# A change to a kernel

A Trainium2 kernel in Tile. Each change is traced through the code before it is run; then its result is given, and at the end why.

## The inputs

From the reference program:

~~~python
D_MODEL = 1024
BATCH = 1
SEQ = 256
DEPTH = 2
MEM_LEN = 256
LRU_WIDTH = D_MODEL // 2
LRU_BLOCKS = 8
LRU_BLOCK_DIM = LRU_WIDTH // LRU_BLOCKS
LRU_CONV = 4
LRU_C = 8.0
NSA_HEADS = 8
NSA_KV_HEADS = 2
HEAD_DIM = 64
CMP_LEN = 32
CMP_STRIDE = 16
CMP_HIDDEN = 128
SEL_BLOCK = 64
SEL_TOP = 16
WINDOW = 512
NSA_QBLOCK = 64
ROPE_THETA = 500000.0
ROT_DIM = HEAD_DIM // 4
SC_WIDTH = D_MODEL
SC_CONV = 3
XA_HEADS = 4
XA_HEAD_DIM = D_MODEL // XA_HEADS
N_GROUPS = 4
EXPERTS_PER_GROUP = 4
N_EXPERTS = N_GROUPS * EXPERTS_PER_GROUP
TOP_K = 2
D_EXPERT = D_MODEL // 2
EPS = 1e-6
NEG = -1e30
FORCE = 1e9
N_EVEN = (DEPTH + 1) // 2
N_ODD = DEPTH // 2
MIX_WIDTH = LRU_WIDTH + NSA_HEADS * HEAD_DIM
EVEN_SPLITS = (LRU_WIDTH, LRU_WIDTH, NSA_HEADS * HEAD_DIM) + (NSA_KV_HEADS * HEAD_DIM,) * 6 + (NSA_HEADS * 3,)
EVEN_PROJ = int(sum(EVEN_SPLITS))
EVEN_OFFSETS = tuple(int(o) for o in np.cumsum(EVEN_SPLITS)[:-1])
kernel_name = 'hybrid_rglru_nsa_shortconv_hmoe'
~~~

The reference program's inputs, by name, type and shape:

~~~text
x: float32 [1, 256, 1024]
mem: float32 [1, 256, 1024]
positions: int32 [1, 256]
norm_mix: float32 [2, 1024]
norm_xattn: float32 [2, 1024]
norm_mem: float32 [2, 1024]
norm_ffn: float32 [2, 1024]
norm_final: float32 [1024]
even_w_in: float32 [1, 1024, 2328]
even_w_out: float32 [1, 1024, 1024]
lru_conv_w: float32 [1, 4, 512]
lru_conv_b: float32 [1, 512]
lru_w_r: float32 [1, 8, 64, 64]
lru_b_r: float32 [1, 512]
lru_w_i: float32 [1, 8, 64, 64]
lru_b_i: float32 [1, 512]
lru_lambda: float32 [1, 512]
nsa_cmp_pos_k: float32 [1, 32, 64]
nsa_cmp_w1_k: float32 [1, 2048, 128]
nsa_cmp_w2_k: float32 [1, 128, 64]
nsa_cmp_pos_v: float32 [1, 32, 64]
nsa_cmp_w1_v: float32 [1, 2048, 128]
nsa_cmp_w2_v: float32 [1, 128, 64]
odd_w_in: float32 [1, 1024, 3072]
odd_conv_w: float32 [1, 3, 1024]
odd_w_out: float32 [1, 1024, 1024]
xa_wq: float32 [2, 1024, 1024]
xa_wk: float32 [2, 1024, 1024]
xa_wv: float32 [2, 1024, 1024]
xa_wo: float32 [2, 1024, 1024]
moe_w_group: float32 [2, 1024, 4]
moe_b_group: float32 [2, 4]
moe_w_expert: float32 [2, 1024, 16]
moe_b_expert: float32 [2, 16]
moe_w_gate: float32 [2, 16, 1024, 512]
moe_w_up: float32 [2, 16, 1024, 512]
moe_w_down: float32 [2, 16, 512, 1024]
~~~

## The kernel

This version passes the check below. Parts that the changes do not touch are left out, as marked.

~~~python
from contextlib import ExitStack, nullcontext
import numpy as np
import concourse.bass as bass
import concourse.tile as tile
from concourse import mybir
from concourse._compat import with_exitstack
F32 = mybir.dt.float32
F32R = mybir.dt.float32r
BF16 = mybir.dt.bfloat16
F16 = mybir.dt.float16
I32 = mybir.dt.int32
AF = mybir.ActivationFunctionType
ALU = mybir.AluOpType
AX = mybir.AxisListType
PSUM = bass.MemoryType.PSUM
D = 1024
T = 256
TT = 2
J = 8
NEG = -1e30
EPS = 1e-6
NE = 16
DE = 512
CAP = 64
NX = 7
SCALE = 1024.0
BREAK = 4
ROWS_PAIRS = 6
C_GELU = 0.7978845608028654
A_GELU = 0.044715
def bits(v, n):
    m, e = np.frexp(v)
    return float(np.ldexp(np.floor(np.ldexp(m, n)), int(e) - n))
def pieces(v, n, count):
    out = []
    for _ in range(count - 1):
        p = bits(v, n)
        out.append(p)
        v -= p
    out.append(float(np.float32(v)))
    return out
TWO_PI = pieces(6.283185307179586476925286766559, 10, 5)
INV_FREQ = [float(v) for v in (500000.0 ** (-np.arange(8) / 8.0)).astype(np.float32)]
@with_exitstack
def hybrid_trunk_kernel(ctx: ExitStack, tc: tile.TileContext, x, mem, positions, norm_mix, norm_xattn,
                        norm_mem, norm_ffn, norm_final, even_w_in, even_w_out, lru_conv_w, lru_conv_b,
                        lru_w_r, lru_b_r, lru_w_i, lru_b_i, lru_lambda, nsa_cmp_pos_k, nsa_cmp_w1_k,
                        nsa_cmp_w2_k, nsa_cmp_pos_v, nsa_cmp_w1_v, nsa_cmp_w2_v, odd_w_in, odd_conv_w,
                        odd_w_out, xa_wq, xa_wk, xa_wv, xa_wo, moe_w_group, moe_b_group, moe_w_expert,
                        moe_b_expert, moe_w_gate, moe_w_up, moe_w_down, out):
    nc = tc.nc
    V, S, P, G = nc.vector, nc.scalar, nc.tensor, nc.gpsimd
    const = ctx.enter_context(tc.tile_pool(name="const", bufs=1))
    act8 = ctx.enter_context(tc.tile_pool(name="act8", bufs=4))
    kvp = ctx.enter_context(tc.tile_pool(name="kvp", bufs=1))
    spl = ctx.enter_context(tc.tile_pool(name="spl", bufs=3))
    sm = ctx.enter_context(tc.tile_pool(name="sm", bufs=2))
    wpool = ctx.enter_context(tc.tile_pool(name="wpool", bufs=6))
    psum = {t: ctx.enter_context(tc.tile_pool(name="ps" + t, bufs=n, space=PSUM))
            for t, n in (("A", 3), ("B", 2), ("C", 2), ("O", 1))}
    mctx = ExitStack()
    mix = mctx.enter_context(tc.tile_pool(name="mix", bufs=1))
    def bank(tag, name="ps"):
        return psum[tag].tile([128, 512], F32, tag=tag, name=name + tag)
    def busy(w, src, n):
        ps = bank("O", "busy")
        for _ in range(n):
            P.matmul(ps[:, 0:src.free_size()], w, src, start=True, stop=True)
    def b8(name, dt=F32):
        return act8.tile([128, 2048], dt, tag="b8", name=name)
    def x8(shape, name, dt=F32):
        return extra.tile(shape, dt, tag="x", name=name)
    def first(n=4000):
        return tc.high_priority(offset=n)
    ones_b = const.tile([128, 128], BF16, name="ones_b")
    V.memset(ones_b, 1.0)
    busy(ones_b, ones_b[:, None, :].to_broadcast([128, 4, 128]), 16)
    h = const.tile([128, TT, D], F32, name="h")
    for tt in range(TT):
        nc.sync.dma_start(h[:, tt, :], x[0, tt * 128:(tt + 1) * 128, :])
    jp = mix.tile([128, 128], I32, name="jp")
    G.iota(jp, pattern=[[1, 128]], base=0, channel_multiplier=-1)
    ident = const.tile([128, 128], F32, name="ident")
    V.tensor_scalar(ident, jp, 0.0, None, op0=ALU.is_equal)
    ident_b = mix.tile([128, 128], BF16, name="ident_b")
    V.tensor_copy(ident_b, ident)
    caus_b = mix.tile([128, 128], BF16, name="caus_b")
    V.tensor_scalar(caus_b, jp, 0.0, NEG, op0=ALU.is_gt, op1=ALU.mult)
    upper_b = const.tile([128, 128], BF16, name="upper_b")
    V.tensor_scalar(upper_b, jp, 0.0, None, op0=ALU.is_gt)
    iota64 = const.tile([128, CAP], F32, name="iota64")
    G.iota(iota64, pattern=[[1, CAP]], base=1, channel_multiplier=0, allow_small_or_imprecise_dtypes=True)
    earlier = const.tile([128, 4, 4], F32, name="earlier")
    G.iota(earlier, pattern=[[1, 4], [-1, 4]], base=0, channel_multiplier=0, allow_small_or_imprecise_dtypes=True)
    V.tensor_scalar(earlier, earlier, 0.0, None, op0=ALU.is_gt)
    cm_i = mix.tile([128, TT, 15], F32, name="cm_i")
    G.iota(cm_i, pattern=[[128, TT], [-16, 15]], base=-31, channel_multiplier=1,
           allow_small_or_imprecise_dtypes=True)
    cm01 = mix.tile([128, TT, 15], F32, name="cm01")
    V.tensor_scalar(cm01, cm_i, 0.0, None, op0=ALU.is_ge)
    cmneg = mix.tile([128, TT, 15], F32, name="cmneg")
    V.tensor_scalar(cmneg, cm_i, 0.0, NEG, op0=ALU.is_lt, op1=ALU.mult)
    two_id = const.tile([128, 20], F32, name="two_id")
    V.tensor_add(two_id, ident[:, 0:20], ident[:, 64:84])
    mhalf = const.tile([128, 2], F32, name="mhalf")
    V.memset(mhalf, -0.5)
    side = const.tile([128, 2], F32, name="side")
    G.iota(side, pattern=[[127, 2]], base=-63, channel_multiplier=1, allow_small_or_imprecise_dtypes=True)
    V.tensor_scalar(side[:, 0:1], side[:, 0:1], 0.0, None, op0=ALU.is_le)
    V.tensor_scalar(side[:, 1:2], side[:, 1:2], 127.0, None, op0=ALU.is_gt)
    pnum = const.tile([128, 1], F32, name="pnum")
    G.iota(pnum, pattern=[[0, 1]], base=0, channel_multiplier=1, allow_small_or_imprecise_dtypes=True)
    dram = ctx.enter_context(tc.tile_pool(name="rows_of", bufs=1, space=bass.MemoryType.DRAM))
    Yd = [[dram.tile([2 * T, 512], F32, name=f"yd{l}{nh}") for nh in range(2)] for l in range(2)]
    def clear_rows():
        z = mix.tile([128, 512], F32, name="zero", tag="Pu", bufs=2)
        G.memset(z, 0.0)
        for l in range(2):
            for nh in range(2):
                for c in range(4):
                    nc.gpsimd.dma_start(Yd[l][nh][c * 128:(c + 1) * 128, :], z)
    gains = {}
    def load_gain(nm, src, l):
        t = const.tile([128, J], F32, name=f"{nm}{l}")
        nc.sync.dma_start(t, src[l].rearrange("(p j) -> p j", j=J))
        gains[nm, l] = t
    rows = mix.tile([88, 128], F32, name="rows")
# ... lines 128 to 141 left out
    def load_router(l):
        t = const.tile([128, J, 20], F32, name=f"wr{l}")
        nc.sync.dma_start(t[:, :, 0:4], moe_w_group[l].rearrange("(p j) e -> p j e", j=J))
        nc.sync.dma_start(t[:, :, 4:20], moe_w_expert[l].rearrange("(p j) e -> p j e", j=J))
        wr.append(t)
        b = const.tile([128, 20], F32, name=f"rb{l}")
        nc.sync.dma_start(b[:, 0:4], moe_b_group[l:l + 1, :].broadcast_to([128, 4]))
        nc.sync.dma_start(b[:, 4:20], moe_b_expert[l:l + 1, :].broadcast_to([128, 16]))
        rb.append(b)
        g = gains["ffn", l]
        G.tensor_mul(t, t, g[:, :, None].to_broadcast([128, J, 20]))
        G.tensor_scalar(g, g, 1.0 / SCALE, None, op0=ALU.mult)
    def square_sum(src, acc, eng):
        junk = (sm if eng == "S" else mix).tile([128, 512], BF16, name="junk" + eng, tag="junk" + eng, bufs=1)
        if eng == "S":
            S.activation(junk, src, AF.Square, accum_out=acc)
        else:
            V.scalar_tensor_tensor(junk, src, 1.0, src, op0=ALU.mult, op1=ALU.mult, accum_out=acc)
    def sumsq(src, engs="SV"):
        ss = sm.tile([128, 2, TT], F32, name="ss")
        for tt in range(TT):
            for half in range(2):
                square_sum(src[:, tt, half * 512:(half + 1) * 512], ss[:, half, tt:tt + 1], engs[half])
        return ss
    ss_of_h = []
    def h_add(tt, half, ps, ss=None):
        hs = h[:, tt, half * 512:(half + 1) * 512]
        V.tensor_add(hs, hs, ps)
        if ss is not None:
            square_sum(hs, ss[:, half, tt:tt + 1], "S")
    def new_ss():
        ss = sm.tile([128, 2, TT], F32, name="ss2")
        ss_of_h.append(ss)
        return ss
    def rstd_of(ss):
        ms = sm.tile([128, TT], F32, name="ms")
        V.tensor_add(ms, ss[:, 0, :], ss[:, 1, :])
        V.tensor_scalar(ms, ms, 1.0 / D, EPS, op0=ALU.mult, op1=ALU.add)
        rs = sm.tile([128, TT], F32, name="rs")
        G.tensor_tensor(rs, ms, mhalf, op=ALU.pow)
        return rs
    def halves(t):
        return [t[:, tt, :] for tt in range(TT)]
    def norm_T(src, ss, g, name, xs, tags="BC"):
        rs = rstd_of(ss)
        V.tensor_scalar(xs[0], src[:, 0, :], rs[:, 0:1], None, op0=ALU.mult)
        S.activation(xs[1], src[:, 1, :], AF.Copy, scale=rs[:, 1:2])
        hi = b8(name + "h", F32R).rearrange("p (j t) -> p j t", j=J)
        lo = b8(name + "l", F32R).rearrange("p (j t) -> p j t", j=J)
        s4 = [t.rearrange("p (a j) -> p a j", j=J) for t in xs]
        for jp2 in range(J // 2):
            ps = bank(tags[jp2 % len(tags)], "n").rearrange("p (j t) -> p j t", j=2)
# ... lines 194 to 202 left out
    def wtile(shape, name="w"):
        return wpool.tile(shape, F32, tag="w", name=name)
    def load_cols(w2d, c0, n, jlo, jn):
        t = wtile([128, jn, n])
        nc.sync.dma_start(t, w2d.rearrange("(p j) n -> p j n", j=J)[:, jlo:jlo + jn, c0:c0 + n])
        return t
    def load_blk(w2d, c0, n, klo, kn):
        t = wtile([128, kn, n])
        nc.sync.dma_start(t, w2d.rearrange("(k p) n -> p k n", p=128)[:, klo:klo + kn, c0:c0 + n])
        return t
    def split(t):
        a, n = t.shape[1], t.shape[2]
        hi = spl.tile([128, a, n], F32R, tag="hi", name="hi")
        lo = spl.tile([128, a, n], F32R, tag="lo", name="lo")
        S.copy(hi, t)
        V.tensor_sub(lo, t, hi.bitcast(F32))
        return hi, lo
    def unit_splits(t):
        n = t.shape[2]
        per = 1024 // n
        out = []
        for s0 in range(0, t.shape[1], per):
            hi, lo = split(t[:, s0:s0 + per, :])
            out += [(hi[:, jj], lo[:, jj]) for jj in range(per)]
        return out
    def proj_T(loads, xh, xl, ps):
        for load, k0 in loads:
            parts = unit_splits(load())
            for tt in range(TT):
                sl = slice(tt * 128, (tt + 1) * 128)
                for jj, (hi, lo) in enumerate(parts):
                    k = k0 + jj
                    P.matmul(ps[tt], xh[:, k, sl], hi, start=(k == 0), stop=False)
                    P.matmul(ps[tt], xh[:, k, sl], lo, start=False, stop=False)
                    P.matmul(ps[tt], xl[:, k, sl], hi, start=False, stop=(k == J - 1))
            yield
    def proj_F(loads, xh, xl, ps):
        for load, k0 in loads:
# ... lines 241 to 243 left out
            per = 1024 // t.shape[2]
            groups = [range(len(parts))] if k0 + len(parts) == J else [range(i, i + per) for i in range(0, len(parts), per)]
            for js in groups:
                for b in range(nf // 2):
                    for low in range(2):
                        for f in (2 * b, 2 * b + 1):
                            o, fs = ps[b][:, f % 2, :], slice(f * 128, (f + 1) * 128)
                            for jj in js:
                                (hi, lo), k = parts[jj], k0 + jj
                                if low:
                                    P.matmul(o, lo[:, fs], xh[:, k, :], start=False, stop=(k == J - 1),
                                             skip_group_check=True)
                                else:
                                    P.matmul(o, hi[:, fs], xh[:, k, :], start=(k == 0 and f % 2 == 0), stop=False,
                                             skip_group_check=True)
                                    P.matmul(o, hi[:, fs], xl[:, k, :], start=False, stop=False,
                                             skip_group_check=True)
            yield
    def col_loads(w2d, c0, n=512):
        if n == 256:
            return [(lambda: load_cols(w2d, c0, n, 0, 8), 0)]
        return [(lambda j0=j0: load_cols(w2d, c0, n, j0, 4), j0) for j0 in (0, 4)]
    def blk_loads(w2d, c0):
        return [(lambda k0=k0: load_blk(w2d, c0, 512, k0, 4), k0) for k0 in (0, 4)]
    def gen_F(w2d, c0, n, xh, xl, use):
        ps = [bank("A", "F").rearrange("p (f t) -> p f t", f=2) for _ in range(n // 256)]
        for last, _ in enumerate(proj_F(col_loads(w2d, c0, n), xh, xl, ps)):
            if last == (0 if n == 256 else 1):
                for i, b in enumerate(ps):
                    use(i, b)
            yield
    def gen_T(loads, xh, xl, use):
        ps = [bank("A", "T") for _ in range(TT)]
        for last, _ in enumerate(proj_T(loads, xh, xl, ps)):
            if last == 1:
                for tt in range(TT):
                    use(tt, ps[tt])
            yield
    def run(gen, n=10 ** 6):
        for _ in range(n):
            if next(gen, 0) == 0:
                return
    kv_tiles = {}
    def gen_kv(l):
        m = kvp.tile([128, 2048], F32, tag="VM", name=f"mem{l}").rearrange("p (t d) -> p t d", t=TT)
        for tt in range(TT):
            nc.sync.dma_start(m[:, tt, :], mem[0, tt * 128:(tt + 1) * 128, :])
        mh, ml = norm_T(m, sumsq(m, "SS" if l else "SV"), gains["mem", l], f"m{l}", halves(m), tags="BC" if l else "A")
        yield
        KT = kvp.tile([128, J, T], F32, tag="KT", name="KT")
        for half in range(2):
            def use(i, b):
                S.copy(KT[:, half * 4 + 2 * i:half * 4 + 2 * i + 2, :], b)
            yield from gen_F(xa_wk[l], half * 512, 512, mh, ml, use)
        VM = kvp.tile([128, TT, D], F32, tag="VM", name="VM")
        kv_tiles[l] = KT, VM
        for half in range(2):
            def use(tt, b):
                S.copy(VM[:, tt, half * 512:(half + 1) * 512], b)
            yield from gen_T(col_loads(xa_wv[l], half * 512), mh, ml, use)
    def out_proj(loads_of, xh, xl):
        ss = new_ss()
        for half in range(2):
            def use(tt, b):
                h_add(tt, half, b, ss)
            run(gen_T(loads_of(half), xh, xl, use))
    def cross_attn(l, kv, n_before, n_mid):
        run(kv, n_before)
        with first():
            xh, xl = norm_T(h, ss_of_h[-1], gains["xat", l], "xa", halves(x8([128, TT, D], "xs")))
        qT = x8([128, J, T], "qT")
        for half in range(2):
            def use(i, b):
                S.copy(qT[:, half * 4 + 2 * i:half * 4 + 2 * i + 2, :], b)
            run(gen_F(xa_wq[l], half * 512, 512, xh, xl, use))
        run(kv, n_mid)
        KT, VM = kv_tiles[l]
        Pt = x8([128, TT, 4, T], "Pt")
        PT = x8([128, 2, 4, T], "PT")
# ... lines 323 to 325 left out
        def score(u):
            tt, hp = units[u]
            s = sco[u] = bank("B", "s").rearrange("p (h m) -> p h m", h=2)
            for hh in range(2):
                hd = 2 * hp + hh
                for k in range(2):
                    P.matmul(s[:, hh, :], qT[:, 2 * hd + k, tt * 128:(tt + 1) * 128], KT[:, 2 * hd + k, :],
                             start=(k == 0), stop=(k == 1))
        with first():
            score(0)
            score(1)
            for u, (tt, hp) in enumerate(units):
                s = sco.pop(u)
                mx = sm.tile([128, 2], F32, name="xmx")
                V.tensor_reduce(mx, s, axis=AX.X, op=ALU.max)
                nm = sm.tile([128, 2], F32, name="xnm")
                V.tensor_scalar(nm, mx, -scale, None, op0=ALU.mult)
                su = sm.tile([128, 2], F32, name="xsu")
# ... lines 344 to 346 left out
                rc = sm.tile([128, 2], F32, name="xrc")
# ... lines 348 to 370 left out
    def route(mp, l, hT, rs, between):
        lg_ps = bank("C", "lg")[:, 0:T]
        lgT = mp.tile([128, T], F32, name="lgT", tag="s2", bufs=3)
# ... lines 374 to 383 left out
        for tt in range(TT):
            P.matmul(lp[:, tt, :], lgT[:, tt * 128:(tt + 1) * 128], two_id, start=True, stop=True)
        busy(ident, lgT, 6)
        def small(name, *shape):
            return sm.tile([128] + list(shape), F32, name=name, bufs=1)
        NG = 5 * TT
        lo = small("lo", NG, 4)
# ... lines 391 to 394 left out
        scratch = mp.tile([128, 512], F32, name="scratch", tag="s2", bufs=3)
        above, ties = (scratch[:, i * 160:(i + 1) * 160].rearrange("p (g e f) -> p g e f", e=4, f=4) for i in (0, 1))
        V.tensor_tensor(ties, a, b, op=ALU.is_equal)
        V.tensor_mul(ties, ties, earlier[:, None, :, :].to_broadcast([128, NG, 4, 4]))
        V.tensor_tensor(above, a, b, op=ALU.is_gt)
        V.tensor_add(above, above, ties)
        rank = small("rank", NG, 4)
        V.tensor_reduce(rank, above, axis=AX.X, op=ALU.add)
# ... lines 403 to 405 left out
        def experts(x):
            return x.rearrange("p (t g) e -> p t g e", t=TT)[:, :, 1:5, :]
        def group_of(x):
            return x.rearrange("p (t g) e -> p t g e", t=TT)[:, :, 0, :]
        shape = [128, TT, 4, 4]
        gsel = group_of(one)[:, :, :, None].to_broadcast(shape)
        selb = sm.tile([128, TT, NE], BF16, name="selb", bufs=1)
        V.tensor_tensor(selb.rearrange("p t (g e) -> p t g e", g=4), experts(s12), gsel, op=ALU.mult)
        cps = bank("C", "cnt")[:, 0:48].rearrange("p (a e) -> p a e", a=3)
        P.matmul(cps[:, 0, :], upper_b, selb[:, 0, :], start=True, stop=True)
        P.matmul(cps[:, 1, :], ones_b, selb[:, 0, :], start=True, stop=False)
        P.matmul(cps[:, 1, :], upper_b, selb[:, 1, :], start=False, stop=True)
        P.matmul(cps[:, 2, :], ones_b, selb[:, 0, :], start=True, stop=False)
        P.matmul(cps[:, 2, :], ones_b, selb[:, 1, :], start=False, stop=True)
        posm = small("posm", TT, NE)
        V.scalar_tensor_tensor(posm, cps[:, 0:2, :], 1.0, selb, op0=ALU.add, op1=ALU.mult)
        m1, m2 = small("m1", NG), small("m2", NG)
        V.tensor_reduce(m1, lo, axis=AX.X, op=ALU.max)
# ... lines 424 to 436 left out
        wa, wb = small("wa", NG), small("wb", NG)
        V.tensor_scalar(wa, m2, 1.0, None, op0=ALU.add)
        V.reciprocal(wa, wa)
        w5 = wa.rearrange("p (t g) -> p t g", t=TT)
        G.tensor_mul(w5, w5, gs[:, :, None].to_broadcast([128, TT, 5]))
        G.tensor_mul(wb, wa, m2)
        first_w = small("first_w", NG, 4)
        G.tensor_mul(first_w, one, wa[:, :, None].to_broadcast([128, NG, 4]))
        G.tensor_mul(two, two, wb[:, :, None].to_broadcast([128, NG, 4]))
        G.tensor_add(two, two, first_w)
        gate = small("gate", TT, NE)
        G.tensor_tensor(gate.rearrange("p t (g e) -> p t g e", g=4), experts(two), gsel, op=ALU.mult)
        vals = sm.tile([128, TT, NE, 5], BF16, name="vals", bufs=1)
        left = small("left", TT, NE)
        G.tensor_copy(vals[:, :, :, 0], gate)
        G.tensor_sub(left, gate, vals[:, :, :, 0])
        G.tensor_copy(vals[:, :, :, 1], left)
        G.tensor_sub(vals[:, :, :, 2], left, vals[:, :, :, 1])
        G.tensor_copy(vals[:, :, :, 3], pnum[:, :, None].to_broadcast([128, TT, NE]))
        for tt in range(TT):
            G.tensor_scalar(vals[:, tt, :, 4].rearrange("p (g e) -> p g e", g=4), rank[:, tt * 5 + 1:tt * 5 + 5, :],
                            2.0, float(tt - 8), op0=ALU.mult, op1=ALU.add)
        cmax = small("cmax", 1)
        V.tensor_reduce(cmax, cps[:, 2, :], axis=AX.X, op=ALU.max)
        over = sm.tile([128, 1], I32, name="over", bufs=1)
        V.tensor_scalar(over, cmax, float(-CAP), None, op0=ALU.add)
        return gate, vals, posm, over
    def dispatch(mp, l, xs, gate, vals, posm, e0, n, by_rows):
        Pm = mp.tile([128, TT, n, CAP], F16, name="Pm", tag="s2", bufs=3)
        PG = None if by_rows else mp.tile([128, TT, n, CAP], F32, name="PG", tag="s2", bufs=3)
        for tt in range(TT):
            V.tensor_tensor(Pm[:, tt], iota64[:, None, :].to_broadcast([128, n, CAP]),
                            posm[:, tt, e0:e0 + n, None].to_broadcast([128, n, CAP]), op=ALU.is_equal)
            if not by_rows:
                G.tensor_tensor(PG[:, tt], Pm[:, tt],
                                gate[:, tt, e0:e0 + n, None].to_broadcast([128, n, CAP]), op=ALU.mult)
        N = n * CAP
        Xg = [mp.tile([128, J, 128], F32, name="XgT", tag="XgT", bufs=2) for _ in range(n // 2)]
        per = 512 // N
        def gather(lo, hi):
            banks = {}
            for j0 in range(lo, hi, per):
                ps = bank("B", "g").rearrange("p (j s) -> p j s", j=per)
                for jj in range(per):
                    i = 0
                    for tt in range(TT):
                        for part in xs:
                            P.matmul(ps[:, jj, :], part[:, tt, :, j0 + jj],
                                     Pm[:, tt].rearrange("p e s -> p (e s)"), start=(i == 0), stop=(i == 3))
                            i += 1
                banks[j0] = ps
            for pi in range(n // 2):
                for j in range(lo, hi):
                    src, g = banks[j // per * per][:, j % per, pi * 128:(pi + 1) * 128], gains["ffn", l][:, j:j + 1]
                    if j % 2:
                        S.activation(Xg[pi][:, j, :], src, AF.Copy, scale=g)
                    else:
                        V.tensor_scalar(Xg[pi][:, j, :], src, g, None, op0=ALU.mult)
        pairs = [[X] for X in Xg]
        def rest():
            for pi in range(n // 2):
                if by_rows:
                    vp = bank("C", "pt")[:, 0:10]
                    for tt in range(TT):
                        P.matmul(vp, Pm[:, tt, 2 * pi:2 * pi + 2, :].rearrange("p e s -> p (e s)"),
                                 vals[:, tt, e0 + 2 * pi:e0 + 2 * pi + 2, :].rearrange("p e c -> p (e c)"),
                                 start=(tt == 0), stop=(tt == TT - 1))
                    v2 = sm.tile([128, 2, 5], F32, name="v2")
                    V.tensor_tensor(v2, vp.rearrange("p (e c) -> p e c", e=2),
                                    side[:, :, None].to_broadcast([128, 2, 5]), op=ALU.mult)
                    V.tensor_add(v2[:, 0, :], v2[:, 0, :], v2[:, 1, :])
                    gsl = sm.tile([128, 1], F32, name="gslr", bufs=3)
                    V.tensor_reduce(gsl, v2[:, 0, 0:3], axis=AX.X, op=ALU.add)
                    row = sm.tile([128, 1], I32, name="row", bufs=3)
                    V.scalar_tensor_tensor(v2[:, 1, 0:1], v2[:, 0, 4:5], 128.0, v2[:, 0, 3:4], op0=ALU.mult, op1=ALU.add)
                    V.tensor_scalar(row, v2[:, 1, 0:1], 1024.0, None, op0=ALU.add)
                    pairs[pi] += [row, gsl]
                    continue
                PT = mp.tile([128, T], F32R, name="PT", bufs=1)
                gsl = mp.tile([128, 1], F32, name="gsl", bufs=3)
                pj = sm.tile([128, T], BF16, name="pj", tag="junkS", bufs=1)
                ptp = bank("C", "pt")[:, 0:T]
                for tt in range(TT):
                    P.transpose(ptp[:, tt * 128:(tt + 1) * 128],
                                PG[:, tt, 2 * pi:2 * pi + 2, :].rearrange("p e s -> p (e s)"), ident)
                V.tensor_scalar(PT, ptp, 0.0, None, op0=ALU.is_gt)
                S.activation(pj, ptp, AF.Copy, accum_out=gsl)
                pairs[pi] += [PT, gsl]
        gather(0, J)
        return pairs, rest
    DOWN = [(0, D, 0, 2), (0, D, 2, 2)]
    DOWN_LAST = [(0, 512, 0, 4), (512, 512, 0, 2), (512, 512, 2, 2)]
    DOWN_ROWS = [(c0, 512, j, 1) for c0 in (0, 512) for j in range(4)]
    def pair_chunks(l, e0, step, down):
        parts = []
        for w3 in (moe_w_gate[l], moe_w_up[l]):
            parts.append([([step, DE], w3[e0 + i].rearrange("(p j) f -> p j f", j=J)[:, j0:j0 + step, :])
                          for j0 in range(0, J, step) for i in range(2)])
        w3 = [moe_w_down[l][e0 + i].rearrange("(p j) n -> p j n", j=4) for i in range(2)]
        parts.append([([jn, cn], w3[i][:, j0:j0 + jn, c0:c0 + cn]) for c0, cn, j0, jn in down for i in range(2)])
        return parts
    def chunks_in_turn(l):
        for e in range(0, NE, 2):
            yield from sum(pair_chunks(l, e, 1, DOWN_ROWS), [])
    def chunks_ahead(l):
        down = []
        for n in range(NE // 2):
            gate, up, next_down = pair_chunks(l, 2 * n, 4, DOWN_LAST if n == NE // 2 - 1 else DOWN)
            yield from down + gate + up if n == BREAK else gate + down + up
            down = next_down
        yield from down
    class Stream:
        def __init__(self, chunks, ring):
            self.chunks, self.ring, self.n, self.ready = list(chunks), ring, 0, []
            for _ in ring:
                self.load()
        def load(self):
            if self.n == len(self.chunks):
                return
            (rows_, cols), src = self.chunks[self.n]
            left, whole = len(self.chunks) - self.n, len(self.chunks) % len(self.ring)
            slot = self.ring[-left if left <= whole else self.n % len(self.ring)]
            self.n += 1
            n = rows_ // len(slot)
            views = []
            for i, (pool, tag) in enumerate(slot):
                t = pool.tile([128, n, cols], F32, tag=tag, name="we")
                nc.sync.dma_start(t, src[:, i * n:(i + 1) * n, :])
                views += [t[:, k, :] for k in range(n)]
            self.ready.append(views)
        def take(self, n):
            out, self.ready = self.ready[:n], self.ready[n:]
            return out
        def used(self, n):
            for _ in range(n):
                self.load()
    class Direct:
        def __init__(self, chunks, pool):
            self.chunks, self.pool = chunks, pool
        def take(self, n):
            t = self.pool.tile([128, n, 1, 512], F32, tag="XgT", name="wov", bufs=2)
            for i in range(n):
                G.dma_start(t[:, i], next(self.chunks)[1])
            return [[t[:, i, 0, :]] for i in range(n)]
        def used(self, n):
            pass
    def expert_pair(mp, l, stream, pair, step, cuts, by_rows, ss=None, rest=None):
        XgT = pair[0]
        acc = {}
        for nm in "gu":
            acc[nm] = bank("A", "e" + nm)
            for j0 in range(0, J, step):
                with first() if rest else nullcontext():
                    ws = stream.take(2)
                    for jj in range(step):
                        j = j0 + jj
                        for i in range(2):
                            P.matmul(acc[nm][i * 64:(i + 1) * 64, :], XgT[:, j, i * 64:(i + 1) * 64], ws[i][jj],
                                     start=(j == 0), stop=(j == J - 1))
                    stream.used(2)
                    if rest:
                        rest()
                        rest = None
                if nm == "g" and j0 + step in (J // 2, J):
                    yield
        PT, gsl = pair[1:]
        hs = mp.tile([128, DE], F32, name="hs", tag="s2", bufs=3)
        S.activation(hs, acc["g"], AF.Tanh, scale=0.5)
        V.scalar_tensor_tensor(hs, hs, 1.0, acc["g"], op0=ALU.add, op1=ALU.mult)
        V.scalar_tensor_tensor(hs, hs, 0.5, acc["u"], op0=ALU.mult, op1=ALU.mult)
        yield
        hp = bank("C", "h").rearrange("p (j s) -> p j s", j=4)
        h4 = hs.rearrange("p (f j) -> p f j", j=4)
        for j in range(4):
            P.transpose(hp[:, j, :], h4[:, :, j], ident)
        hT = mp.tile([128, 4, 128], F32, name="hT", tag="s2", bufs=3)
        S.copy(hT, hp)
        yield
        py = [bank("A", "ey"), bank("O", "ey")]
        def down(nh, j, i, w):
            P.matmul(py[nh][i * 64:(i + 1) * 64, :], hT[:, j, i * 64:(i + 1) * 64], w,
                     start=(j == 0), stop=(j == 3))
        def back_by_rows(nh):
            y = mp.tile([128, 512], F32, name="y", tag="s2", bufs=3)
            if nh:
                V.tensor_scalar(y, py[nh], gsl, None, op0=ALU.mult)
            else:
                S.activation(y, py[nh], AF.Copy, scale=gsl)
            G.indirect_dma_start(out=Yd[l][nh], out_offset=bass.IndirectOffsetOnAxis(ap=PT[:, 0:1], axis=0), in_=y,
                                 in_offset=None, bounds_check=2 * T - 1, oob_is_err=False)
        def back(nh):
            if by_rows:
                return back_by_rows(nh)
            yh, yl = (mp.tile([128, 512], F32R, name=nm, tag="s2", bufs=3) if ss is None else
                      spl.tile([128, 512], F32R, name=nm, tag=t) for nm, t in (("yh", "hi"), ("yl", "lo")))
            S.activation(yh, py[nh], AF.Copy, scale=gsl)
            V.scalar_tensor_tensor(yl, py[nh], gsl, yh.bitcast(F32), op0=ALU.mult, op1=ALU.subtract)
            for tt in range(TT):
                po = bank("B", "po")
                ts_ = slice(tt * 128, (tt + 1) * 128)
                P.matmul(po, PT[:, ts_], yh, start=True, stop=False)
                P.matmul(po, PT[:, ts_], yl, start=False, stop=True)
                h_add(tt, nh, po, ss)
        for c0, cn, j0, jn in cuts:
            ws = stream.take(2)
            halves = range(c0 // 512, (c0 + cn) // 512)
            for jj in range(jn):
                for nh in halves:
                    for i in range(2):
                        down(nh, j0 + jj, i, ws[i][jj][:, nh * 512 - c0:nh * 512 - c0 + 512])
            stream.used(2)
# ... lines 648 to 650 left out
    def moe(l, ring, fill=None, n_fill=0):
        with ExitStack() as mctx:
            mp = mctx.enter_context(tc.tile_pool(name=f"moe{l}", bufs=1, reuse_waits="tile"))
# ... lines 654 to 656 left out
            with first():
                rs = rstd_of(ss_of_h[-1])
                hT = [mp.tile([128, J // 2, T], F32, name="hTr", tag="XgT", bufs=2) for _ in range(2)]
                s4 = h.rearrange("p t (a j) -> p t a j", j=J)
                for jp2 in range(J // 2):
                    ps = bank("BC"[jp2 % 2], "n").rearrange("p (j t) -> p j t", j=2)
                    for jj in range(2):
                        for tt in range(TT):
                            P.transpose(ps[:, jj, tt * 128:(tt + 1) * 128], s4[:, tt, :, 2 * jp2 + jj], ident)
                    (S.copy if jp2 % 2 else V.tensor_copy)(hT[jp2 // 2][:, jp2 % 2 * 2:jp2 % 2 * 2 + 2, :], ps)
                xsb = act8.tile([128, 2, TT, D], F16, tag="b8", name="xs")
                xsh, xsl = xsb[:, 0], xsb[:, 1]
                rsx = sm.tile([128, TT], F32, name="rsx")
                V.tensor_scalar(rsx, rs, SCALE, None, op0=ALU.mult)
                V.tensor_scalar(xsh[:, 0, :], h[:, 0, :], rsx[:, 0:1], None, op0=ALU.mult)
                S.activation(xsh[:, 1, :], h[:, 1, :], AF.Copy, scale=rsx[:, 1:2])
                def low_part():
                    V.scalar_tensor_tensor(xsl[:, 0, :], h[:, 0, :], rsx[:, 0:1], xsh[:, 0, :],
                                           op0=ALU.mult, op1=ALU.subtract)
                    for c in (slice(0, 512), slice(512, D)):
                        t = mp.tile([128, 512], F32, name="xt", tag="XgT", bufs=2)
                        S.activation(t, h[:, 1, c], AF.Copy, scale=rsx[:, 1:2])
                        G.tensor_sub(xsl[:, 1, c], t, xsh[:, 1, c])
                xs = [xsb[:, i].rearrange("p t (a j) -> p t a j", j=J) for i in range(2)]
                gate, vals, posm, over = route(mp, l, hT, rs, low_part)
                posm2 = sm.tile([128, TT, NE], F32, name="posm2", bufs=1)
                G.tensor_copy(posm2, posm)
            def overflow():
                n_over = nc.values_load(over[0:1, 0:1])
                with tc.If(n_over > 0):
                    with tc.For_i(0, 3, 1):
                        V.tensor_scalar(posm2, posm2, float(-CAP), None, op0=ALU.add)
                        rest = Direct(chunks_in_turn(l), mp)
                        for e in range(0, NE, 2):
                            pairs, last_part = dispatch(mp, l, xs, gate, vals, posm2, e, 2, True)
                            last_part()
                            run(expert_pair(mp, l, rest, pairs[0], 1, DOWN_ROWS, True))
            def add_rows():
                for r in range(2):
                    yr = x8([128, TT, D], "yr")
                    for tt in range(TT):
                        for nh in range(2):
                            nc.gpsimd.dma_start(yr[:, tt, nh * 512:(nh + 1) * 512],
                                                Yd[l][nh][r * T + tt * 128:r * T + (tt + 1) * 128, :])
                    for tt in range(TT):
                        V.tensor_add(h[:, tt, :], h[:, tt, :], yr[:, tt, :])
            def experts():
                for n in range(NE // 2):
                    with first() if n == 0 else nullcontext():
                        (pair,), last_part = dispatch(mp, l, xs, gate, vals, posm, 2 * n, 2, n < ROWS_PAIRS)
                        if n:
                            last_part()
                    last = n == NE // 2 - 1
                    if last:
                        add_rows()
                    yield expert_pair(mp, l, stream, pair, 4, DOWN_LAST if last else DOWN, n < ROWS_PAIRS,
                                      new_ss() if last else None, None if n else last_part)
            pairs = experts()
            cur = next(pairs)
            run(cur, 3)
            for n in range(1, NE // 2):
                if n == BREAK:
                    run(cur)
                    overflow()
                    cur = next(pairs)
                    run(cur, 3)
                    continue
                nxt = next(pairs)
                run(nxt, 1)
                run(cur, 1)
                run(nxt, 1)
                run(cur)
                run(nxt, 1)
                cur = nxt
            run(cur)
    def even_mixer(kv_fill):
        w = even_w_in[0]
        load_gain("mix", norm_mix, 0)
        xh, xl = norm_T(h, sumsq(h), gains["mix", 0], "x",
                        halves(kvp.tile([128, TT, D], F32, tag="KT", name="xs")))
        Xp = mix.tile([128, 2, 2, 128], F32, name="Xp")
        def use_kc(i, ps):
            for kv in range(2):
                for g in range(2):
                    for par in range(2):
                        (V.tensor_copy if par else S.copy)(Xp[par * 64:(par + 1) * 64, kv, g, :],
                                                           ps[g * 64:(g + 1) * 64, kv, par::2])
        run(gen_F(w, 1536, 256, xh, xl, use_kc))
        wgl = mix.tile([128, J, 24], F32, name="wgl")
        nc.sync.dma_start(wgl, w.rearrange("(p j) n -> p j n", j=J)[:, :, 2304:2328])
        load_rows()
        pos_i = mix.tile([128, TT], I32, name="pos_i")
        nc.sync.dma_start(pos_i, positions[0].rearrange("(t p) -> p t", p=128))
        w2 = {}
        for nm, src in (("k", nsa_cmp_w2_k), ("v", nsa_cmp_w2_v)):
            t = mix.tile([128, 64], F32, name=f"w2{nm}")
            nc.sync.dma_start(t, src[0])
            w2[nm] = t
        kv_tm = mix.tile([128, TT, 512], F32, name="kv_tm")
        run(gen_T(col_loads(w, 1792), xh, xl, lambda tt, b: S.copy(kv_tm[:, tt, :], b)))
        glh = mix.tile([128, J, 24], F32R, name="glh")
        gll = mix.tile([128, J, 24], F32R, name="gll")
# ... lines 759 to 765 left out
        glT = mix.tile([24, T], F32, name="glT")
# ... lines 767 to 770 left out
        for src in (nsa_cmp_w1_k, nsa_cmp_w1_v):
            t = wtile([128, 16, 128])
            nc.sync.dma_start(t, src[0].rearrange("(c p) n -> p c n", p=128))
            w1t.append(t)
        rp = bank("B", "rp")[:, 0:88]
        P.transpose(rp, rows, ident[0:88, 0:88])
        V.tensor_copy(RT, rp)
        pf = mix.tile([128, TT], F32, name="pf", bufs=1)
        V.tensor_copy(pf, pos_i)
        def t16(name):
            return mix.tile([128, TT, 8], F32, name=name, bufs=1)
# ... lines 782 to 786 left out
        def rint(o, i, sc):
            V.tensor_scalar(o, i, sc, magic, op0=ALU.mult, op1=ALU.add)
            V.tensor_scalar(o, o, -magic, None, op0=ALU.add)
# ... lines 790 to 792 left out
        def red(kk, f):
            V.scalar_tensor_tensor(r, kk, -f, r, op0=ALU.mult, op1=ALU.add)
# ... lines 795 to 812 left out
        q_tm = mix.tile([128, TT, 512], F32, name="q_tm", tag="qtm")
        def use_q(tt, b):
            S.copy(q_tm[:, tt, :].rearrange("p (hh g d) -> p g hh d", g=2, hh=4),
                   b.rearrange("p (g hh d) -> p g hh d", g=2, hh=4))
        run(gen_T(col_loads(w, 1024), xh, xl, use_q))
        kcT = mix.tile([128, 15], F32, name="kcT")
        vc = mix.tile([15, 2, 64], F32, name="vc")
        for kv in range(2):
            Xq = mix.tile([128, 16, 2, 15], F32, name="Xq", tag="Pu", bufs=2)
# ... lines 822 to 831 left out
            hcT = mix.tile([128, 30], F32, name="hcT")
            t1 = mix.tile([128, 30], F32, name="ht1")
# ... lines 834 to 840 left out
            for g in range(2):
                if kv == 0:
                    P.matmul(o2[g * 64:(g + 1) * 64, 0:15], w2["k"], hcT[:, g * 15:(g + 1) * 15],
                             start=True, stop=True)
                else:
                    P.matmul(o2[0:15, g * 64:(g + 1) * 64], hcT[:, g * 15:(g + 1) * 15], w2["v"],
                             start=True, stop=True)
            if kv == 0:
                V.tensor_copy(kcT, o2[:, 0:15])
            else:
                V.tensor_copy(vc, o2[0:15, 0:128].rearrange("p (g d) -> p g d", g=2))
        qr = mix.tile([128, TT, 512], F32, name="qr", tag="qr")
        G.tensor_copy(qr.rearrange("p t (h d) -> p (t h) d", d=64)[:, :, 16:],
                      q_tm.rearrange("p t (h d) -> p (t h) d", d=64)[:, :, 16:])
        rt = [mix.tile([128, 8, 8], F32, name=f"rt{i}", bufs=1) for i in range(4)]
        def rope(srcs, dsts, tt, n):
            a, b = srcs
            shp = [128, n, 8]
            c_b = cs[:, tt, None, :].to_broadcast(shp)
            s_b = sn[:, tt, None, :].to_broadcast(shp)
            tl = [t[:, 0:n, :] for t in rt]
            V.tensor_mul(tl[0], a, c_b)
            V.tensor_mul(tl[1], b, s_b)
            V.tensor_mul(tl[2], b, c_b)
            V.tensor_mul(tl[3], a, s_b)
            V.tensor_sub(dsts[0], tl[0], tl[1])
            V.tensor_add(dsts[1], tl[2], tl[3])
        qnT = mix.tile([128, 4, T], F32, name="qnT")
        qrT = mix.tile([128, 4, T], F32, name="qrT")
        kT = mix.tile([128, 2, T], F32, name="kT")
# ... lines 871 to 887 left out
        gates = mix.tile([128, TT, 8, 3], F32, name="gates")
# ... lines 889 to 894 left out
        xlr = mix.tile([128, 4, T + 3], F32, name="xlr", tag="xlr")
# ... lines 896 to 898 left out
        on = mix.tile([128, 4, T], F32, name="on")
        for tt in range(TT):
            ts_ = slice(tt * 128, (tt + 1) * 128)
            O4 = bank("O", "O").rearrange("p (h t) -> p h t", h=4)
            Pc = mix.tile([128, 2, 4, 15], F32, name="Pc")
            for g in range(2):
                s = bank("B", "s")[:, 0:60].rearrange("p (h n) -> p h n", h=4)
                for hh in range(4):
                    P.matmul(s[:, hh, :], qnT[g * 64:(g + 1) * 64, hh, ts_], kcT[g * 64:(g + 1) * 64, :],
                             start=True, stop=True)
                V.tensor_add(Pc[:, g], s, cmneg[:, tt, None, :].to_broadcast([128, 4, 15]))
            Pc8 = Pc.rearrange("p g h n -> p (g h) n")
            mx = mix.tile([128, 8], F32, name="cmx", bufs=2)
# ... lines 912 to 914 left out
            su = mix.tile([128, 8], F32, name="csu", bufs=2)
# ... lines 916 to 920 left out
            for g in range(2):
# ... lines 922 to 924 left out
                PcT = mix.tile([15, 4, 128], F32, name="PcT", tag="PTu", bufs=2)
                S.copy(PcT, pt)
                P.matmul(O4[g * 64:(g + 1) * 64], vc[:, g, :], PcT, start=True, stop=False, skip_group_check=True)
            nh = 4 if tt == 0 else 2
            N = 128 * (tt + 1)
            units = [(br, h0) for br in range(2) for h0 in range(0, 4, nh)]
            for ui, (br, h0) in enumerate(units):
                Pu = mix.tile([128, 2, nh, N], F32, name="Pu", tag="Pu", bufs=2)
                ss = [bank("B", "s").rearrange("p (h n) -> p h n", h=nh) for _ in range(2)]
                for g in range(2):
                    P.matmul(ss[g][:, :, N - 128:N], ident_b, caus_b[:, None, :].to_broadcast([128, nh, 128]),
                             start=True, stop=False, skip_group_check=True)
                for hh in range(nh):
                    for g in range(2):
                        P.matmul(ss[g][:, hh, :], qrT[g * 64:(g + 1) * 64, h0 + hh, ts_],
                                 kT[g * 64:(g + 1) * 64, br, 0:N], start=False, stop=(hh == nh - 1),
                                 skip_group_check=True)
                mx = mix.tile([128, 2, nh], F32, name="smx", tag="smx", bufs=2)
                for g in range(2):
                    V.tensor_reduce(mx[:, g, :], ss[g], axis=AX.X, op=ALU.max)
                nm = mix.tile([128, 2, nh], F32, name="snm", tag="snm", bufs=2)
                V.tensor_scalar(nm, mx, -sc, None, op0=ALU.mult)
                su = mix.tile([128, 2, nh], F32, name="ssu", tag="ssu", bufs=2)
# ... lines 948 to 954 left out
                for g in range(2):
# ... lines 956 to 960 left out
                    PT = mix.tile([128, tt + 1, nh, 128], F32, name="PTu", tag="PTu", bufs=2)
                    (S.copy if g else V.tensor_copy)(PT, pt)
                    for kb in range(tt + 1):
                        P.matmul(O4[g * 64:(g + 1) * 64, h0:h0 + nh, :],
                                 kv_tm[:, kb, br * 256 + 128 + g * 64:br * 256 + 192 + g * 64], PT[:, kb],
                                 start=False, stop=(br == 1 and h0 + nh == 4 and kb == tt), skip_group_check=True)
            S.copy(on[:, :, ts_], O4)
        lam = RT[:, 28:32]
        def t4(name):
            return mix.tile([128, 4], F32, name=name, bufs=1)
# ... lines 971 to 975 left out
        G.tensor_tensor(y, ee, y, op=ALU.pow)
# ... lines 977 to 990 left out
        hb = mix.tile([128, 8], F32, name="hb", bufs=1)
        V.tensor_scalar(hb, RT[:, 20:28], 0.5, None, op0=ALU.mult)
        bd = {}
        for nm, src in (("r", lru_w_r), ("i", lru_w_i)):
            t = mix.tile([128, 4, 128], F32, name=f"bd{nm}")
# ... lines 996 to 1001 left out
        gel = mix.tile([128, 4, T], F32, name="gel")
        run(gen_F(w, 512, 512, xh, xl, lambda i, b: S.copy(gel[:, 2 * i:2 * i + 2, :], b)))
        xc = mix.tile([128, 4, T], F32, name="xc", tag="qr")
        tr = mix.tile([128, 4, T], F32, name="tr")
        ti = mix.tile([128, 4, T], F32, name="ti")
        rc = mix.tile([128, 4, T], F32, name="rc", tag="qtm")
        tg = mix.tile([128, 4, T], F32, name="tg", tag="xlr")
# ... lines 1009 to 1013 left out
        for b in range(4):
            ps = bank("A", "lg").rearrange("p (f t) -> p f t", f=2)
            for i, nm in enumerate("ri"):
                P.matmul(ps[:, i, :], bd[nm][:, b, :], xc[:, b, :], start=True, stop=True)
            for i, dst in enumerate((tr, ti)):
                S.activation(dst[:, b, :], ps[:, i, :], AF.Tanh, bias=hb[:, 4 * i + b:4 * i + b + 1], scale=0.5)
# ... lines 1020 to 1025 left out
        G.tensor_scalar(tg, tg, A_GELU, 1.0, op0=ALU.mult, op1=ALU.add)
        G.tensor_mul(tg, tg, gel)
        S.activation(tg, tg, AF.Tanh, scale=C_GELU)
        G.tensor_scalar(tg, tg, 1.0, None, op0=ALU.add)
# ... lines 1030 to 1043 left out
        def loads(half):
            c0 = half * 512
            def attn_rows():
                b = wtile([128, 4, 512])
                for g in range(2):
                    nc.sync.dma_start(b[g * 64:(g + 1) * 64], even_w_out[0, 512 + g * 256:768 + g * 256, c0:c0 + 512]
                                      .rearrange("(k d) n -> d k n", d=64))
                return b
            return [(lambda: load_blk(even_w_out[0], c0, 512, 0, 4), 0), (attn_rows, 4)]
        out_proj(loads, yh, yl)
    def odd_mixer(kv, n_before):
        w = odd_w_in[0]
        busy(ident, h[:, 0, 512:768], 8)
        with first():
            xh, xl = norm_T(h, ss_of_h[-1], gains["mix", 1], "x",
                            [spl.tile([128, D], F32, name="xs", tag=t) for t in ("hi", "lo")])
# ... lines 1060 to 1077 left out
            def use_b(i, ps):
                y2 = yc[:, 2 * i:2 * i + 2, :]
                fs = slice(4 * half + 2 * i, 4 * half + 2 * i + 2)
                V.tensor_mul(y2, y2, ps)
                S.copy(yh[:, fs, :], y2)
                V.tensor_sub(yl[:, fs, :], y2, yh[:, fs, :].bitcast(F32))
            run(gen_F(w, c0, 512, xh, xl, use_b))
        out_proj(lambda half: blk_loads(odd_w_out[0], half * 512), yh, yl)
    RT = const.tile([128, 88], F32, name="RT")
# ... lines 1087 to 1089 left out
    extra = ctx.enter_context(tc.tile_pool(name="extra", bufs=NX, reuse_waits="tile"))
# ... lines 1091 to 1094 left out
    x, b = [[(extra, "x")]], [[(act8, "b8")]]
    ring = (x * (NX - 3) + b + [[(kvp, "KT")]] + x * 2 + [[(kvp, "VM")]] + x + b * 2 + [[(wpool, "w")]] * 6
            + [[(spl, "hi"), (spl, "lo")]] * 3)
    moe(0, ring)
# ... lines 1099 to 1107 left out
    gf = extra.tile([128, D], F32, name="gf", tag="x")
# ... lines 1109 to 1111 left out
    for n, (half, tt, sl) in enumerate(quarters):
        (V if n == 3 else G).tensor_mul(hg[tt][:, sl], h[:, tt, sl], gf[:, sl])
    rs = rstd_of(ss_of_h[-1])
    for half, tt, sl in quarters:
        if half:
            S.activation(hg[tt][:, sl], hg[tt][:, sl], AF.Copy, scale=rs[:, tt:tt + 1])
        else:
            V.tensor_scalar(hg[tt][:, sl], hg[tt][:, sl], rs[:, tt:tt + 1], None, op0=ALU.mult)
        nc.sync.dma_start(out[0, tt * 128:(tt + 1) * 128, sl], hg[tt][:, sl])
_INS = ['x', 'mem', 'positions', 'norm_mix', 'norm_xattn', 'norm_mem', 'norm_ffn', 'norm_final', 'even_w_in',
# ... lines 1122 to 1125 left out
_OUTS = [((1, 256, 1024), 'float32')]
def kernel(**inputs):
# ... lines 1128 to 1131 left out
    for name in _INS:
        a = np.ascontiguousarray(inputs[name])
        arrays[f"in_{name}_dram"] = a
        args.append(nc.dram_tensor(f"in_{name}_dram", a.shape, mybir.dt.from_np(a.dtype), kind="ExternalInput").ap())
    for i, (shape, dtype) in enumerate(_OUTS):
        dt = mybir.dt.from_np(np.dtype(dtype))
        args.append(nc.dram_tensor(f"out_{i}_dram", shape, dt, kind="ExternalOutput").ap())
# ... lines 1139 to 1143 left out
~~~

## The check

Each version is built for the chip and then run in the instruction-level simulator with its race detector on. The run must end, and the outputs must be finite and agree with the reference within bounds. A version can fail by a data race, a semaphore race, a deadlock, NaN or inf, wrong values, a read of memory that it has not written, or a refusal by the build. The simulator fills memory that was never written with NaN and refuses most reads of bytes that still belong to an earlier tile. Tile gives a tile its slot at its first write; tiles of one tag take their slots in the order in which the code first writes them, while other ready work may be reordered; a deadlock over slots is found when the kernel is built.

## Change 1, to the kernel above

~~~diff
--- before.py
+++ after.py
@@ -22,7 +22,7 @@
 NE = 16
 DE = 512
 CAP = 64
-NX = 7
+NX = 6
 SCALE = 1024.0
 BREAK = 4
 ROWS_PAIRS = 6
@@ -461,7 +461,7 @@
         over = sm.tile([128, 1], I32, name="over", bufs=1)
         V.tensor_scalar(over, cmax, float(-CAP), None, op0=ALU.add)
         return gate, vals, posm, over
-    def dispatch(mp, l, xs, gate, vals, posm, e0, n, by_rows):
+    def dispatch(mp, l, xs, gate, vals, posm, e0, n, by_rows, x_tag="XgT"):
         Pm = mp.tile([128, TT, n, CAP], F16, name="Pm", tag="s2", bufs=3)
         PG = None if by_rows else mp.tile([128, TT, n, CAP], F32, name="PG", tag="s2", bufs=3)
         for tt in range(TT):
@@ -471,7 +471,7 @@
                 G.tensor_tensor(PG[:, tt], Pm[:, tt],
                                 gate[:, tt, e0:e0 + n, None].to_broadcast([128, n, CAP]), op=ALU.mult)
         N = n * CAP
-        Xg = [mp.tile([128, J, 128], F32, name="XgT", tag="XgT", bufs=2) for _ in range(n // 2)]
+        Xg = [mp.tile([128, J, 128], F32, name="XgT", tag=x_tag, bufs=2 if x_tag == "XgT" else 1) for _ in range(n // 2)]
         per = 512 // N
         def gather(lo, hi):
             banks = {}
@@ -574,10 +574,12 @@
         def __init__(self, chunks, pool):
             self.chunks, self.pool = chunks, pool
         def take(self, n):
-            t = self.pool.tile([128, n, 1, 512], F32, tag="XgT", name="wov", bufs=2)
-            for i in range(n):
-                G.dma_start(t[:, i], next(self.chunks)[1])
-            return [[t[:, i, 0, :]] for i in range(n)]
+            out = []
+            for _ in range(n):
+                t = self.pool.tile([128, 1, 512], F32, tag="y", name="wov", bufs=2)
+                G.dma_start(t, next(self.chunks)[1])
+                out.append([t[:, 0, :]])
+            return out
         def used(self, n):
             pass
     def expert_pair(mp, l, stream, pair, step, cuts, by_rows, ss=None, rest=None):
@@ -617,7 +619,7 @@
             P.matmul(py[nh][i * 64:(i + 1) * 64, :], hT[:, j, i * 64:(i + 1) * 64], w,
                      start=(j == 0), stop=(j == 3))
         def back_by_rows(nh):
-            y = mp.tile([128, 512], F32, name="y", tag="s2", bufs=3)
+            y = mp.tile([128, 512], F32, name="y", bufs=2)
             if nh:
                 V.tensor_scalar(y, py[nh], gsl, None, op0=ALU.mult)
             else:
@@ -688,7 +690,7 @@
                         V.tensor_scalar(posm2, posm2, float(-CAP), None, op0=ALU.add)
                         rest = Direct(chunks_in_turn(l), mp)
                         for e in range(0, NE, 2):
-                            pairs, last_part = dispatch(mp, l, xs, gate, vals, posm2, e, 2, True)
+                            pairs, last_part = dispatch(mp, l, xs, gate, vals, posm2, e, 2, True, "XgO")
                             last_part()
                             run(expert_pair(mp, l, rest, pairs[0], 1, DOWN_ROWS, True))
             def add_rows():
@@ -716,9 +718,10 @@
             run(cur, 3)
             for n in range(1, NE // 2):
                 if n == BREAK:
+                    nxt = next(pairs)
                     run(cur)
                     overflow()
-                    cur = next(pairs)
+                    cur = nxt
                     run(cur, 3)
                     continue
                 nxt = next(pairs)
~~~

### Trace

1. The hunks in order.
 - `NX = 7` to `NX = 6`: pool `extra`, tag "x", loses one slot; `ring` is built from `x * (NX - 3)`.
 - `dispatch` gains `x_tag="XgT"`.
 - The `Xg` tile takes tag `x_tag`, with bufs 2 for "XgT" and otherwise 1.
 - `Direct.take` goes from one "XgT" tile of [128, n, 1, 512] to n tiles of [128, 1, 512], tag "y", bufs 2.
 - `back_by_rows`: `y` goes from tag "s2" (bufs 3) to its default tag "y", bufs 2.
 - `overflow` passes "XgO".
 - At `n == BREAK`, `next(pairs)` moves ahead of `run(cur)` and `overflow()`.

2. Space. One "x" slot holds [128, TT, D] F32, 8 KiB per partition, so `extra` gives back 8192 bytes. In `mp` the additions are XgO, 8·128·4 = 4096 bytes with one slot, and "y", 512·4 = 2048 bytes with two slots, 4096 bytes. The sum is 8192 added and 8192 released. Net growth is zero, and `extra` stays open while `mp` is open, so the peak inside `moe` is unchanged. "XgT" remains 4096 bytes per slot: the hTr tile is 4·256·4 = 4096 and the old `wov` was 2·512·4 = 4096. No space refusal follows from this.

3. Ring with NX = 6. It was x·4 + b + KT + x·2 + VM + x + b·2 + w·6 + spl·3, with 7 x entries. It is now 3 + 2 + 1 = 6 x entries against 6 bufs. The ring length goes from 4+1+1+2+1+1+2+6+3 = 21 to 20. Does the chunk count still map slots soundly? `chunks_ahead` gives, per ordinary pair, gate 2·2 = 4, up 4, down 4, so 12; the last has down 6, so 14. The total is 7·12 + 14 = 98. Before, 98 % 21 = 14; now 98 % 20 = 18.

4. In `load`, `left <= whole` picks `ring[-left]`. For the last 18 chunks (n = 80..97), n = 80 has left 18 and takes ring[-18] = ring[2]; n = 79 took ring[19]. So the tail skips ring[0] and ring[1], both x. The rotation of the x tag is implicit: tiles of one tag take slots as released. Does the sequence within each tag stay consistent with prefetch depth? `__init__` issues 20 loads, and each `used(2)` adds two after two are consumed, so 20 chunks are outstanding. In steady state load n re-enters the slot entry of chunk n−20, already taken when `used` is called. At n = 80 the entry ring[2] was held by chunk 62, and n−20 = 60 is consumed, not 62.

5. Follow that. When chunk 80 is loaded, chunks up to 61 are consumed. Entry ring[2] is tag x, and the x pool entries are 0, 1, 2, 5, 6, 8. Chunks 60 and 61 sat in entries 0 and 1, both x, so two x slots are free. Chunk 80 takes one x slot and entry 5's, 6's and 8's chunks come later in turn. Chunk 81 is ring[3], tag b, held by chunk 63, which is not yet consumed when 81 is issued; its write must wait for 63's release. The DMA waits on nc.sync, and chunk 63 is already loaded and is consumed by matmuls with no dependence on 81. The wait is satisfiable. Before the change whole = 14 and 7·... skipped entries 0..6 likewise, so such waits lagged too; here the lag is two entries.

6. What runs behind nc.sync during that lag? Further chunk loads; consumption is in the order of loading. A chunk m in the tail waits for chunk m−18 at the latest, and m−18 is consumed before m. No cycle forms. The slots x freed for entries 0 and 1 at the tail leave 2 x slots unused by the stream.

7. `add_rows` uses `yr = x8(...)`, one x slot per r, issued at the last pair when `next(pairs)` reaches n = 7. Can it get a slot? Those two x writes come after the x-tagged loads emitted so far in code order. At that point pair 6 has not finished. When is the generator advanced to n = 7? In the iteration n = 7: `nxt = next(pairs)` while `cur` is pair 6, having run three yields.

8. Consumption at that moment. The yields in `expert_pair` are: after gate half, after full gate, after tanh, after hT, then down. `run(cur, 3)` or the run(nxt) 1+1+1 pattern ends after the third yield, so gate and up are consumed. Consumption order must match the chunk order: gate+up of pair n, then down of n−1, then gate of n+1 and so on: `gate + down + up`. For iteration n: `run(nxt,1)` takes the first half of the gate. The first yield is at j0+step = 4, i.e. 2 chunks; `run(cur,1)` takes nothing (hT); `run(nxt,1)` takes gate's other 2; `run(cur)` takes down, 4; `run(nxt,1)` takes up. That is gate + down + up. At BREAK = 4, down comes first. All this order is unchanged, since `next(pairs)` itself takes no chunk.

9. At iteration 7 the consumed count is 6·12 + 8 = 80, and loaded is min(98, 100) = 98. So every stream load is already emitted before `add_rows`. The x tail loads are chunks 80 (entry 2), 83 and 84 (entries 5, 6), 86 (entry 8): four x tiles. The previous x tiles, entries 5, 6, 8 of the 60s, are 65, 66, 68, all below 80 and consumed. So of 6 x slots four are held by the tail and two are free for the two `yr`. This matches the skip of entries 0 and 1. With 21 entries and 14 in the tail, entries 0..6 were skipped, with five of seven x free; both counts serve.

10. Anything else in x during `moe`? `x8` in cross attention before it: qT, Pt, PT, xs; four tiles, at most six slots, though part of `cross_attn` is left out. Released tiles let later ones in. The `moe` call for layer 1 is in left-out lines, as is the Stream's construction in `moe`. The printed `ring` is computed from NX, so it adapts.

11. Now the BREAK move. `next(pairs)` at n = 4 emits `dispatch` for pair 4 plus `last_part()`, ahead of pair 3's remainder. n = 4 < ROWS_PAIRS = 6, so `by_rows` is true. It writes Pm ("s2"), Xg ("XgT"), then v2, gslr and row in `sm`. Ordinary iterations do the same ahead of `run(cur)`: `nxt = next(pairs)`. Slots of s2: pair 3's `hs` is live at this point and Pm is second. `run(cur)` then writes hT third; no `PG`, since by_rows. `y` no longer takes s2. Three slots suffice.

12. Across `overflow`: pair 4's Xg is read only after overflow (`run(cur, 3)`). Which slots does overflow touch? "XgO" (1), "y" (2), and "s2" for Pm, hs, hT; XgT is no longer used inside, so pair 4's XgT survives. Could the pair 4 tile be held over the If? Yes, in XgT, whose second slot belongs to pair 3 and is free. Pm of pair 4 is finished by its gather and `last_part`, both before.

13. The `row` and `gslr` tiles: `sm`, bufs 3. Pair 4's are allocated before `overflow`, read after it by `back_by_rows`. Inside the body eight pairs each write row and gslr with bufs 3. Pair 4 holds one slot, pair 3's are freed after its `run(cur)`, and the body rotates over the remaining two. But does rotation permit that? Tile allocates from a free pool by release, so a live slot is not reused; if order were strictly cyclic the body's third `row` would want pair 4's slot.

14. That is the question that decides. Loop order: pair 4 slot a; body e=0 slot b, e=2 slot c, e=4 needs a or b. The pool description says slots come "from free pool" with a release per tile that depends on all accessors, so b, released after e=0's scatter, is taken. No cyclic demand is stated. The same test holds for the single XgO slot: e=2's XgO waits for e=0's gate and up matmuls, which do not depend on it.

15. "y" inside overflow: `take(2)` allocates two wov tiles, filling both slots; matmuls read them; the next take reuses them. DOWN_ROWS runs (c0, j) for c0 = 0 four times, then 512. `back_by_rows` of each half follows after its matmuls, its call site partly left out; its `y` waits for a wov released by matmuls already emitted. Tiles share size 2048 bytes. wov is [128, 1, 512], `next(self.chunks)[1]` is [128, 1, 512]: step 1 of DE = 512 and jn = 1, cn = 512. Shapes agree, and `out.append([t[:, 0, :]])` gives `ws[i][jj]` with jj = 0. Each wov is written wholly before its read.

16. Scatter overlap: pair 3's `indirect_dma_start`s to Yd and the loop's are ordered through Tile's DRAM tiles as before. The `junkS`, v2 and PSUM tags A, B, C, O: pair 4's gather uses bank B, and vp uses C, both finished before the If. Pair 4's acc banks are taken only at `run(cur, 3)`, so nothing in PSUM spans the loop. `posm2` is separate from `posm`.

17. In the If body, reads of the outer `gains`, `vals`, `xs` are unchanged. Forecast: the version passes. The riskiest new access is pair 4's Xg, `row` and `gslr` held over the loop; XgO keeps XgT out of it and three row slots leave two for the body.

Verdict before the run: it passes the check (chance of passing: 77 in 100).

### Result

The version deadlocked.

~~~text
DeadlockException: Deadlock detected!
Tile vals_8035 (needed by I-8041, InstTensorCopy from kernel.py::455) is waiting for a slot of tag 'vals' (without tag= or offset=, a tile's tag is its name) of pool 'sm' (bufs=1); all of that tag's slots are held by vals_2759.
Tile gslr_3532 (needed by I-3466, BassTileConditionalBlock from kernel.py::688) is waiting for a slot of tag 'gslr' (without tag= or offset=, a tile's tag is its name) of pool 'sm' (bufs=3); only 1 of that tag's slots is held (by gslr_3411), but this control-flow block can't start until as many are free as its body uses.
Tile we_5297 (needed by I-5298, InstDMACopy from kernel.py::564) is waiting for a slot of tag 'x' of pool 'extra' (bufs=6); all of that tag's slots are held by we_3179, we_3339, we_3341, we_3351, we_3435, we_3445.
Tile we_5299 (needed by I-5300, InstDMACopy from kernel.py::564) is waiting for a slot of tag 'b8' of pool 'act8' (bufs=4); all of that tag's slots are held by we_3181, we_3191, we_3353, xs_2667.
Tile we_5311 (needed by I-5312, InstDMACopy from kernel.py::564) is waiting for a slot of tag 'w' of pool 'wpool' (bufs=6); all of that tag's slots are held by we_3193, we_3265, we_3267, we_3284, we_3286, we_3298.
Tile we_5410 (needed by I-5411, InstDMACopy from kernel.py::564) is waiting for a slot of tag 'hi' of pool 'spl' (bufs=3); all of that tag's slots are held by we_3300, we_3312, we_3316.
Tile we_5412 (needed by I-5413, InstDMACopy from kernel.py::564) is waiting for a slot of tag 'lo' of pool 'spl' (bufs=3); all of that tag's slots are held by we_3302, we_3314, we_3318.
Tile we_5459 (needed by I-5460, InstDMACopy from kernel.py::564) is waiting for a slot of tag 'KT' of pool 'kvp' (bufs=1); all of that tag's slots are held by we_3433.
Tile we_5484 (needed by I-5485, InstDMACopy from kernel.py::564) is waiting for a slot of tag 'VM' of pool 'kvp' (bufs=1); all of that tag's slots are held by we_3447.
[cut]
~~~

## Trying a fix

The `gslr` line names the block at line 688, the If in `overflow`: one of three slots is held, by `gslr_3411`, and the block waits until as many are free as its body uses. Its eight dispatches use all three. The moved `nxt = next(pairs)` makes pair 4 write `gslr` before `overflow()`, yet `back_by_rows` reads it after. The holder waits behind the block, so step 14's two remaining slots do not suffice. The `x`, `b8`, `w` and `vals` lines likely follow; the message is cut. `row` has the same count and lifetime. The body needs its own slots for both, as XgO gives XgT; merely raising bufs could let the body use the extra slot too. Outside two pairs overlap, so two slots serve; inside, one.

~~~diff
--- before.py
+++ after.py
@@ -506,7 +506,7 @@
                                     side[:, :, None].to_broadcast([128, 2, 5]), op=ALU.mult)
                     V.tensor_add(v2[:, 0, :], v2[:, 0, :], v2[:, 1, :])
-                    gsl = sm.tile([128, 1], F32, name="gslr", bufs=3)
+                    gsl = sm.tile([128, 1], F32, name="gslr", tag="gslr" + x_tag, bufs=2 if x_tag == "XgT" else 1)
                     V.tensor_reduce(gsl, v2[:, 0, 0:3], axis=AX.X, op=ALU.add)
-                    row = sm.tile([128, 1], I32, name="row", bufs=3)
+                    row = sm.tile([128, 1], I32, name="row", tag="row" + x_tag, bufs=2 if x_tag == "XgT" else 1)
                     V.scalar_tensor_tensor(v2[:, 1, 0:1], v2[:, 0, 4:5], 128.0, v2[:, 0, 3:4], op0=ALU.mult, op1=ALU.add)
                     V.tensor_scalar(row, v2[:, 1, 0:1], 1024.0, None, op0=ALU.add)
~~~

The block no longer asks for slots that pair 4 holds. Two plus one slots replace three for each tag, so space stays level. With one slot inside, each dispatch waits only for the previous pair's scaling and scatter, which stand earlier in the code. Pair 4's Pm and v2 are released before the block. The main remaining risk is a later x-slot shortage from `NX = 6` in left-out lines; passing is likely. Chance of passing: 80 in 100.

The patched version passed the check.

The run bears out that giving the body its own `gslr` and `row` slots ends the deadlock; it tested both edits together. The printed part of the message names only `gslr`; that `row` needed the edit too rests on its same count and lifetime. The patched version was not run on a chip. It cures the fault. It gives up slots: three become two outside and one inside. "each dispatch waits only for the previous pair's scaling and scatter" is too narrow: its single XgO slot also waits for the earlier pair's gate and up matmuls.

## Why change 1 failed

A Tile conditional block is scheduled as one unit, which is documented behaviour; that its body's slots must be free before it starts comes from the message. Pair 4's `back_by_rows` could not be moved ahead, since its `hs` and `hT` are first written after the body's "s2" tiles. In the passing kernel `cur = next(pairs)` stood after `overflow()`, so no pair's `gslr` or `row` was live across the block.

On a chip. The build stops while the instructions are being ordered, so no program exists and nothing reaches a chip.

The trace in hindsight. Steps 13 and 14 went wrong. Step 13 had the right tiles, but its "the body rotates over the remaining two" was already false: the block does not start with two free. Step 14 closed it with "b, released after e=0's scatter, is taken", as in straight code. It asked only whether rotation is cyclic, not what a conditional block needs before it starts.

The printed code gave the count: `bufs=3` on both tiles, eight passes of `for e in range(0, NE, 2)` in the block, and one tile of each written before it and read after it. The same change gives `Xg` a separate tag inside the block and leaves `gslr` and `row` shared, which marked the place to check; the patched version separates these two as well.

Step 17 repeats the error as "three row slots leave two for the body". Step 8 first gives the chunk order as gate and up of pair n, then down of n−1; its own end rightly has gate, down, up. The ring counts of steps 3 and 9 hold on a recount, and step 12 is right that pair 4's `XgT` is apart from "XgO".

To carry over. When a change makes tiles live across a Tile control-flow block such as an `If`, count for each tag the slots held at its start by tiles its body does not use plus all the slots its body uses, and compare the sum with the tag's `bufs`, since a release inside the body does not let the block start. Check every tag the held tiles use, small `[128, 1]` ones included.
